# A change to a kernel

A Trainium2 kernel in Tile for eight cores. Each change is traced through the code before it is run; then its result is given, and at the end why.

## The inputs

From the reference program:

~~~python
D_MODEL = 1024
BATCH = 1
SEQ = 256
DEPTH = 2
GRID_W = 64
HEAD_DIM = 64
RMS_EPS = 1e-6
NEG_INF = -1e30
Q_BLOCK = 128
A_HEADS = 4
NA_ROWS_MAX = 8
NA_COLS = 16
B_HEADS = 4
DILATED_BRANCHES = ((128, 1), (512, 4), (2048, 16))
C_HEADS = 8
C_KV_HEADS = 2
ROPE_THETA = 10000.0
A_W = A_HEADS * HEAD_DIM
B_W = B_HEADS * HEAD_DIM
C_W = C_HEADS * HEAD_DIM
C_KV_W = C_KV_HEADS * HEAD_DIM
MIX_W = A_W + B_W + C_W
IN_SPLITS = (A_W, A_W, A_W, B_W, B_W, B_W, C_W, C_KV_W, C_KV_W)
IN_COLS = sum(IN_SPLITS)
N_GROUPS = 4
EXPERTS_PER_GROUP = 8
N_EXPERTS = N_GROUPS * EXPERTS_PER_GROUP
TOP_K_IN_GROUP = 2
D_EXPERT = 512
MOE_BLOCK = 256
kernel_name = "hybrid_na_dilated_gqa_hiermoe_encoder"
_drawn_inputs = setup_float32
def setup_float32(seed: int = 0) -> dict:
    key = jax.random.key(0)
    ks = jax.random.split(key, 16)
    f32 = jnp.float32
    nrm = jax.random.normal
    return {
        "x": nrm(ks[0], (BATCH, SEQ, D_MODEL), f32),
        "norm1_g": 1.0 + 0.05 * nrm(ks[1], (DEPTH, D_MODEL), f32),
        "w_in": nrm(ks[2], (DEPTH, D_MODEL, IN_COLS), f32) * D_MODEL ** -0.5,
        "qk_norm_g": 1.0 + 0.05 * nrm(ks[3], (DEPTH, 3, 2, HEAD_DIM), f32),
        "na_rpb": 0.1 * nrm(ks[4], (DEPTH, A_HEADS, 2 * NA_ROWS_MAX - 1, 2 * NA_COLS - 1), f32),
        "mix_norm_g": 1.0 + 0.05 * nrm(ks[5], (DEPTH, MIX_W), f32),
        "w_out": nrm(ks[6], (DEPTH, MIX_W, D_MODEL), f32) * MIX_W ** -0.5,
        "norm2_g": 1.0 + 0.05 * nrm(ks[7], (DEPTH, D_MODEL), f32),
        "w_router_group": nrm(ks[8], (DEPTH, D_MODEL, N_GROUPS), f32) * D_MODEL ** -0.5,
        "b_router_group": 0.01 * nrm(ks[9], (DEPTH, N_GROUPS), f32),
        "w_router_expert": nrm(ks[10], (DEPTH, D_MODEL, N_EXPERTS), f32) * D_MODEL ** -0.5,
        "b_router_expert": 0.01 * nrm(ks[11], (DEPTH, N_EXPERTS), f32),
        "w_gate": nrm(ks[12], (DEPTH, N_EXPERTS, D_MODEL, D_EXPERT), f32) * D_MODEL ** -0.5,
        "w_up": nrm(ks[13], (DEPTH, N_EXPERTS, D_MODEL, D_EXPERT), f32) * D_MODEL ** -0.5,
        "w_down": nrm(ks[14], (DEPTH, N_EXPERTS, D_EXPERT, D_MODEL), f32) * D_EXPERT ** -0.5,
    }
def setup_float32(seed=0):
    import zlib
    import numpy as np
    out = dict(_drawn_inputs(seed))
    spreads = {}
    factors = {'b_router_group': 5.938, 'b_router_expert': 3.823}
    for name, (base, spread) in spreads.items():
        noise = np.random.default_rng([zlib.crc32(name.encode()), seed]).standard_normal(out[name].shape)
        drawn = base * np.exp(spread * noise) if base else spread * noise
        out[name] = jnp.asarray(drawn.astype(out[name].dtype))
    for name, factor in factors.items():
        out[name] = (out[name] * factor).astype(out[name].dtype)
    return out
def setup_inputs():
    return {k: jnp.asarray(v).astype(jnp.bfloat16) for k, v in setup_float32(0).items()}
~~~

## The kernel

This version passes the check below. Parts that the changes do not touch are left out, as marked.

~~~python
import contextlib
import ml_dtypes
import numpy as np
import concourse.bass as bass
import concourse.tile as tile
from concourse import mybir
BF = mybir.dt.bfloat16
F32 = mybir.dt.float32
I32 = mybir.dt.int32
U32 = mybir.dt.uint32
ALU = mybir.AluOpType
ACT = mybir.ActivationFunctionType
X = mybir.AxisListType.X
XY = mybir.AxisListType.XY
ALLC = ("core_a", "core_b", "hbm")
ENG4 = (mybir.EngineType.PE, mybir.EngineType.Activation, mybir.EngineType.DVE, mybir.EngineType.Pool)
PUMP = ((12, 8, 35, 1), (2, 13, 7, 99))
W1 = (21, 0)
PAD = (14, 0)
GROUPS = [list(range(8))]
EPS = 1e-6
CAP = 96
def input_shard_spec():
    return {
        "x": (None, None, ALLC),
        "norm1_g": (None, ALLC),
        "norm2_g": (None, ALLC),
        "w_out": (None, None, ALLC),
        "w_router_group": (None, ALLC, None),
        "w_router_expert": (None, ALLC, None),
        "w_gate": (None, ALLC, None, None),
        "w_up": (None, ALLC, None, None),
        "w_down": (None, ALLC, None, None),
    }
def _pack(cols, dt):
    off, out, o = {}, [], 0
    for k, v in cols.items():
        off[k] = (o, v.shape[1])
        o += v.shape[1]
        out.append(np.broadcast_to(v, (128, v.shape[1])))
    return np.concatenate(out, 1).astype(dt), off
# ... lines 42 to 58 left out
def _const_bf():
    p = np.arange(128)
    cols = {}
    cols["ident"] = np.eye(128)
    cols["tri"] = (p[:, None] < p[None, :]).astype(np.float32)
    cols["ones"] = np.ones((128, 128))
    cols["iota"] = np.arange(288.0)[None]
    return _pack(cols, ml_dtypes.bfloat16)
def _core_tables():
# ... lines 68 to 70 left out
    for core in range(8):
        for j in range(2):
            q = 128 * j + p
            if core < 4:
# ... lines 75 to 78 left out
                b = np.where(ok, 0.0, -1e30)
            else:
                h = core - 4
                slope = 2.0 ** (-8.0 * (h + 1) / 4)
# ... lines 83 to 100 left out
def kernel(tc, ins, outs):
# ... lines 102 to 110 left out
    with contextlib.ExitStack() as ctx:
        const = ctx.enter_context(tc.sbuf_pool(name="const", bufs=1))
        wexp = ctx.enter_context(tc.sbuf_pool(name="wexp", bufs=5))
        wattn = ctx.enter_context(tc.sbuf_pool(name="wattn", bufs=2))
        ex = ctx.enter_context(tc.sbuf_pool(name="ex", bufs=1))
        sb = ctx.enter_context(tc.sbuf_pool(name="sb", bufs=1))
        sm = ctx.enter_context(tc.sbuf_pool(name="sm", bufs=1))
        psm = ctx.enter_context(tc.psum_pool(name="psm", bufs=4))
        psg = ctx.enter_context(tc.psum_pool(name="psg", bufs=1))
        pst = ctx.enter_context(tc.psum_pool(name="pst", bufs=2))
        gub = [psg.tile([128, 512], F32, name=f"gub{i}") for i in range(2)]
        for g in gub:
            nc.vector.memset(g[:], 0.0)
        def mmt(shape, dt=F32, name="mmt"):
            return psm.tile(shape, dt, tag="mm", name=name)
        def tt(shape, dt=F32, name="tt"):
            return pst.tile(shape, dt, tag="t", name=name)
        cf = const.tile([128, cf_np.shape[1]], F32, name="cf")
        cb = const.tile([128, cb_np.shape[1]], BF, name="cb")
        def CF(k):
            o, n = cf_off[k]
            return cf[:, o:o + n]
        def CB(k):
            o, n = cb_off[k]
            return cb[:, o:o + n]
        ident = CB("ident")
        xin = const.tile([128, 2, 128], BF, name="xin")
# ... lines 138 to 140 left out
        gnb = const.tile([128, 4], BF, name="gnb")
# ... lines 142 to 146 left out
        def after(i, name):
            tc.add_manual_dep(i.ins, name, mybir.DependencyInfo(mybir.DependencyClass.Sync, mybir.DependencyReason.DATA), reason="pace")
        def small(out, in_):
            small_q.append((out, in_))
        last = [None]
        def flush(n=99):
            for o, i_ in small_q[:n]:
                last[0] = nc.sync.dma_start(out=o, in_=i_)
            del small_q[:n]
        def bulk(out, in_, pace=True):
            i = nc.sync.dma_start(out=out, in_=in_)
            if gate[0] is not None:
                after(i, gate[0])
                gate[0] = None
            if pace and len(bulk_q) >= depth[0]:
                after(i, bulk_q[-depth[0]].ins.name)
            bulk_q.append(i)
            flush(1)
        win_t, wout_t, gqk_t, rp_t, wr_t, rb_t, g2_t = [], [], [], [], [], [], []
        def load_win(l):
            win = wattn.tile([128, 8, 384], BF, name="win", bufs=1)
            win_t.append(win)
            w = ins["w_in"][l].rearrange("(k p) n -> p k n", p=128)
            ab = (pid // 4) * 768 + (pid % 4) * 64
            starts = [ab, pid * 64 + 1536, ab + 256, (pid // 4) * 64 + 2048, ab + 512, (pid // 4) * 64 + 2176]
            for i, s in enumerate(starts):
                bulk(win[:, :, 64 * i:64 * i + 64], w[:, :, bass.ds(s, 64)], pace=l > 0)
                yield
        def load_small(l):
            gq = wattn.tile([128, 4, 64], BF, name="gq")
# ... lines 177 to 180 left out
            rp = wattn.tile([128, 2, 256], BF, name="rp")
# ... lines 182 to 187 left out
        def load_small2(l):
            wrb = wattn.tile([128, 36], BF, name="wrb")
# ... lines 190 to 192 left out
            rbb = wattn.tile([128, 40], BF, name="rbb")
            nc.gpsimd.memset(rbb[:], -3e38)
            small(rbb[:, 0:4], ins["b_router_group"][l:l + 1, :].broadcast_to([128, 4]))
            small(rbb[:, 8:40], ins["b_router_expert"][l:l + 1, :].broadcast_to([128, 32]))
            rb_t.append(rbb)
            g2 = wattn.tile([128, 128], BF, name="g2")
            small(g2[:], ins["norm2_g"][l:l + 1, :].broadcast_to([128, 128]))
            g2_t.append(g2)
        def load_wout(l):
            wo = wattn.tile([128, 8, 128], BF, name="wo")
            wout_t.append(wo)
            for s in range(2):
                bulk(wo[64 * s:64 * s + 64, :, :], ins["w_out"][l, 512 * s:512 * s + 512, :].rearrange("(r d) n -> d r n", d=64))
                yield
        wts = [[[None] * 3 for _ in range(4)] for _ in range(2)]
        def load_w(l, e, kind, halves=False):
            name = ("wg", "wu", "wd")[kind]
            dst = wexp.tile([128, 4, 1024] if kind == 2 else [128, 8, 512], BF, name=name)
            wts[l][e][kind] = dst
            kk = dst.shape[1]
            v = ins[("w_gate", "w_up", "w_down")[kind]][l, e].rearrange("(k p) n -> p k n", p=128)
            for hh in range(4):
                ks, ns = slice(hh * kk // 4, (hh + 1) * kk // 4), slice(None)
                if halves:
                    ks, ns = slice(2 * (hh % 2), 2 * (hh % 2) + 2), slice(512 * (hh // 2), 512 * (hh // 2) + 512)
                bulk(dst[:, ks, ns], v[:, ks, ns])
                yield
# ... lines 220 to 241 left out
        def pump(n, ins_=None, d=5):
            depth[0] = d
            if ins_ is not None:
                gate[0] = ins_.ins.name
            for _ in range(n):
                if next(pieces, pieces) is pieces:
                    assert not small_q
                    break
        tab = const.tile([128, 1152], BF, name="tab")
        flip = tab[:, 1024:1152]
        iot = const.tile([128, 8], U32, name="iot")
        mg = const.tile([128, 2], BF, name="mg")
# ... lines 254 to 258 left out
        for _ in range(4):
# ... lines 260 to 264 left out
        for _ in win0:
# ... lines 266 to 275 left out
        rel = const.tile([128, 1], F32, name="rel")
        blk = const.tile([128, 2], F32, name="blk")
# ... lines 278 to 280 left out
        nhalf = const.tile([128, 8], F32, name="nhalf")
        nc.vector.memset(nhalf[:], -0.5)
        gn = const.tile([128, 4], F32, name="gn")
        mgf = const.tile([128, 2], F32, name="mgf")
        hTall = ex.tile([128, 8, 256], BF, name="hTall")
        OTall = ex.tile([128, 8, 256], BF, name="OTall")
        h2all = ex.tile([128, 8, 256], BF, name="h2all")
        yrc = [ex.tile([128, 8, 128], BF, name=f"yrc{j}") for j in range(2)]
        lga = [ex.tile([128, 8, 82], F32, name="lga")] * 2
        s1a = [ex.tile([128, 9, 2], F32, name=f"s1a{l}") for l in range(2)]
        for l in range(2):
            nc.vector.memset(s1a[l][:, 8], EPS)
        s2a = [ex.tile([128, 8, 4], F32, name=f"s2a{l}") for l in range(2)]
        hTj = [hTall[:, 4 * j:4 * j + 4, :].rearrange("p a (b c) -> p (a b) c", b=2) for j in range(2)]
        OTj = [OTall[:, 4 * j:4 * j + 4, :].rearrange("p a (b c) -> p (a b) c", b=2) for j in range(2)]
        oall = hTj
        shared = [h2all, *yrc, lga[0], *s2a]
        AG = "R p f -> S p R f"
        x2 = sb.tile([128, 2, 128], F32, name="x2")
        neg1 = const.tile([128, 2], F32, name="neg1")
        nc.vector.memset(neg1[:], -1.0)
        eps2 = const.tile([128, 2, 2], F32, name="eps2")
        nc.vector.memset(eps2[:, :, 0], EPS / 4)
        nc.vector.memset(eps2[:, :, 1], EPS / 8)
        with tc.collective(replica_groups=GROUPS, shared_outs=[t[:] for t in shared] + [t[:, 0:8] for t in s1a] + hTj + OTj, sems=23) as cc, \
                tc.manual_schedule(engines={*ENG4, mybir.EngineType.SP}):
            sems = cc.sems
            def send(dst, src, sem):
                cc.remote_dma_broadcast_einops(dst, src, remote_sem=sem, repeat=AG)
            def recv(dst, sem):
                cc.wait_inc(sem, 16, acquire=[dst])
            def powm(r, v, shape):
                nh = nhalf[:, 0:int(np.prod(shape[1:]))]
                if len(shape) == 3:
                    nh = nh.rearrange("p (a b) -> p a b", a=shape[1])
                nc.gpsimd.tensor_tensor(r, v, nh, ALU.pow)
            def warm(n, early=False):
                src = xin[:].rearrange("p a b -> p (a b)") if early else cb[:, 0:384]
                for _ in range(n):
                    nc.tensor.matmul(gub[0][:, 0:src.shape[1]], lhsT=ident, rhs=src, start=True, stop=True)
            iw = sb.tile([128, 2, 136], BF, name="iw")
            identf = sb.tile([128, 128], F32, name="identf")
            nc.gpsimd.tensor_copy(identf[:], ident)
            nc.gpsimd.tensor_copy(iw[:, :, 0:128], ident.unsqueeze(1).broadcast_to([128, 2, 128]))
            tabs = []
            def gain_tables(l, engs):
                eng = engs[0]
                gq = gqk_t[l]
                gtab = sb.tile([128, 2, 4, 64], F32, name="gtab")
                gsin = sb.tile([128, 2, 2, 64], F32, name="gsin")
                gs = sb.tile([128, 4, 64], F32, name="gs")
                eng.tensor_scalar(gs[:, 0:2, :], gq[:, 0:2, :], 0.125, None, ALU.mult)
                eng.tensor_copy(gs[:, 2:4, :], gq[:, 2:4, :])
                gc = gs[:, 1:4:2, :]
                gv = gc.rearrange("p q (a s f) -> p q a s f", a=2, s=2)
                for j in range(2):
                    eng = engs[j]
                    eng.tensor_copy(gtab[:, j, 0:4:2, :], gs[:, 0:4:2, :])
                    eng.tensor_tensor(gtab[:, j, 1:4:2, :], gc,
                                            CF("cos")[:, 64 * j:64 * j + 64].unsqueeze(1).broadcast_to([128, 2, 64]), ALU.mult)
                    sv = CF("sin")[:, 64 * j:64 * j + 64].rearrange("p (a s f) -> p a s f", a=2, s=2)
                    ov = gsin[:, j].rearrange("p q (a s f) -> p q a s f", a=2, s=2)
                    for s in range(2):
                        eng.tensor_tensor(ov[:, :, :, s, :], gv[:, :, :, 1 - s, :],
                                                sv[:, :, s, :].unsqueeze(1).broadcast_to([128, 2, 2, 16]), ALU.mult)
                tabs.append((gtab, gsin))
            x1T = None
            for l in range(2):
                S = sems[10 * l:10 * l + 10]
                xgT = sb.tile([128, 256], BF, name="xgT")
                ss1 = sm.tile([128, 2], F32, name="ss1")
                if l == 0:
# ... lines 353 to 357 left out
                    for j in range(2):
                        js = slice(128 * j, 128 * j + 128)
                        nc.vector.tensor_scalar(xgT[:, js], pxf[:, js], gn[:, 0:1], None, ALU.mult)
                        send(hTj[j], xgT[:, js], S[8 * j])
                    nc.gpsimd.tensor_copy(x2[:], xin[:])
                else:
                    for j in range(2):
                        recv(yrc[j][:], Sp[6 + j])
                        js = slice(128 * j, 128 * j + 128)
                        if j == 0:
                            pxs = sm.tile([128, 128], F32, name="pxs", tag="junk")
                            nc.vector.tensor_reduce(pxs[:], yrc[0][:].rearrange("p r t -> p t r"), X, ALU.add)
                        else:
                            pxs = mmt([128, 128], name="px")
                            for R in range(8):
                                nc.tensor.matmul(pxs[:], lhsT=ident, rhs=yrc[1][:, R, :], start=(R == 0), stop=(R == 7))
                        i = nc.vector.scalar_tensor_tensor(xgT[:, js], pxs[:], gn[:, 1:2], x1gT[:, js], ALU.mult, ALU.add)
                        send(hTj[j], xgT[:, js], S[8 * j])
                    pump(PUMP[1][0], i, 2)
                    x2 = sb.tile([128, 2, 128], F32, name="x2")
                    for j in range(2):
                        px = tt([128, 128], name="pxn")
                        for R in range(8):
                            nc.tensor.matmul(px[:], lhsT=yrc[j][:, R, :], rhs=ident, start=(R == 0), stop=(R == 7))
                        nc.vector.tensor_tensor(x2[:, j], px[:], x1[:, j], ALU.add)
                for j in range(2):
                    jk1 = sm.tile([128, 128], F32, name="jk1", tag="junk")
                    nc.scalar.activation(jk1[:], (x2 if l else xin)[:, j], ACT.Square, scale=1.0 / 32, accum_out=ss1[:, j:j + 1])
                send(s1a[l][:, 0:8], ss1[:], S[1])
                if l:
                    pump(PUMP[1][1], nc.gpsimd.memset(rel[:], 0.0))
                warm(W1[l], l == 0)
                pps, sqs = [], []
                for j in range(2):
                    recv(hTj[j], S[8 * j])
                    pp = mmt([128, 256], name="proj")
                    for R in range(8):
                        nc.tensor.matmul(pp[:], lhsT=hTj[j][:, R, :], rhs=win_t[l][:, R, 0:256],
# ... lines 396 to 398 left out
                for j in range(2):
                    for R in range(8):
                        nc.tensor.matmul(pv_[:, j], lhsT=hTj[j][:, R, :], rhs=win_t[l][:, R, 256:384],
                                         start=(R == 0), stop=(R == 7))
                sca = [mmt([128, 256], name=f"scA{j}") for j in range(2)]
                for j in range(2):
                    nc.tensor.matmul(sca[j][:], lhsT=ident, rhs=tab[:, 256 * j:256 * j + 256], start=True, stop=False)
                    nc.tensor.matmul(sca[j][:], lhsT=flip, rhs=rp_t[l][:, j, :], start=False, stop=False)
                    nc.tensor.matmul(sca[j][:], lhsT=ident, rhs=tab[:, 512 + 256 * j:768 + 256 * j], start=False, stop=False)
                warm(4)
                recv(s1a[l][:, 0:8], S[1])
                v1 = sm.tile([128, 2], F32, name="v1")
                ev1 = sm.tile([128, 2], F32, name="ev1")
                i = nc.vector.tensor_reduce(v1[:], s1a[l][:].rearrange("p r j -> p j r"), X, ALU.add)
                nc.vector.tensor_scalar(ev1[:], v1[:], EPS, None, ALU.mult)
                r1 = sm.tile([128, 2], F32, name="r1")
                powm(r1[:], v1[:], [128, 2])
                if l == 0:
                    gain_tables(0, (nc.vector, nc.gpsimd))
                gtab, gsin = tabs[l]
                qkT = sb.tile([128, 2, 2, 128], BF, name="qkT")
                V = sb.tile([128, 2, 128], BF, name="V")
                r4s, uns = [], []
                def norm_a(j):
                    sq = sm.tile([128, 4, 64], F32, name="sqp", tag="s1k", bufs=4)
                    nc.scalar.activation(sq[:].rearrange("p a b -> p (a b)"), pps[j][:, 0:256], ACT.Square)
                    ss4 = sm.tile([128, 4], F32, name="ss4", bufs=2)
                    nc.vector.tensor_reduce(ss4[:], sq[:], X, ALU.add)
                    r4 = sm.tile([128, 4], F32, name="r4", bufs=2)
                    r4v = sm.tile([128, 4], F32, name="r4v", bufs=2)
                    nc.vector.tensor_scalar(r4v[:], ss4[:], 1.0 / 64, ev1[:, j:j + 1], ALU.mult, ALU.add)
                    powm(r4[:], r4v[:], [128, 4])
                    r4s.append(r4)
                def rope(j):
                    un = sm.tile([128, 4, 64], F32, name="un", tag="s1k", bufs=4)
                    ppv = pps[j][:, 0:256].rearrange("p (i d) -> p i d", i=4)
                    nc.vector.tensor_tensor(un[:], ppv, gtab[:, j], ALU.mult)
                    cs = sm.tile([128, 2, 64], F32, name="cs", bufs=2)
                    pv = ppv[:, 1:4:2, :].rearrange("p q (a s f) -> p q a s f", a=2, s=2)
                    csv = cs[:].rearrange("p q (a s f) -> p q a s f", a=2, s=2)
                    gsv = gsin[:, j].rearrange("p q (a s f) -> p q a s f", a=2, s=2)
                    for s in range(2):
                        nc.vector.tensor_tensor(csv[:, :, :, s, :], pv[:, :, :, 1 - s, :], gsv[:, :, :, s, :], ALU.mult)
                    uns.append((un, cs))
                def rope_add(j):
                    un, cs = uns[j]
                    nc.vector.tensor_tensor(un[:, 1:4:2, :], un[:, 1:4:2, :], cs[:], ALU.add)
                def norm_b(j):
                    qk = sm.tile([128, 4, 64], BF, name="qk", bufs=2)
                    nc.vector.tensor_tensor(qk[:], uns[j][0][:], r4s[j][:].unsqueeze(2).broadcast_to([128, 4, 64]), ALU.mult)
                    pq = tt([128, 2, 128], BF, name="pq")
                    for i in range(2):
                        nc.tensor.transpose(pq[:, i, :], qk[:].rearrange("p a b -> p (a b)")[:, 128 * i:128 * i + 128], ident)
                    return pq
# ... lines 453 to 456 left out
                if l == 0:
                    nc.gpsimd.tensor_copy(mgf[:], mg[:])
                for j in range(2):
                    nc.scalar.activation(V[:, j, :], pv_[:, j], ACT.Copy, scale=r1[:, j:j + 1])
# ... lines 461 to 467 left out
                warm(2)
                scc = [mmt([128, 256], name=f"scC{j}") for j in range(2)]
                sc = [sca[0][:], sca[1][:], scc[0][:], scc[1][:]]
                for s in range(2):
# ... lines 472 to 475 left out
                nm = sm.tile([128, 4], F32, name="nm")
                lsum = sm.tile([128, 4], F32, name="lsum")
                rl = sm.tile([128, 4], F32, name="rl")
                PP = sb.tile([128, 2048], BF, name="PP", tag="A4")
                P = PP[:, 0:1024].rearrange("p (a b) -> p a b", a=4)
                PT = PP[:, 1024:2048].rearrange("p (a b c) -> p a b c", a=4, b=2)
# ... lines 482 to 487 left out
                OT = sb.tile([128, 256], BF, name="OT")
                sqo = sb.tile([128, 256], F32, name="sq1")
# ... lines 490 to 502 left out
                for j in range(2):
                    op = mmt([128, 128], name=f"op{j}")
                    for s in range(2):
                        for jk in range(2):
# ... lines 507 to 520 left out
                sso = sm.tile([128, 4], F32, name="sso")
# ... lines 522 to 524 left out
                if l == 0:
                    nc.gpsimd.tensor_copy(gn[:, 2:4], gnb[:, 2:4])
                wrg = sm.tile([128, 40], F32, name="wrg")
                nc.gpsimd.memset(wrg[:], 0.0)
                nc.gpsimd.tensor_scalar(wrg[:, 0:4], wr_t[l][:, 0:4], gn[:, 2 + l:3 + l], None, ALU.mult)
                nc.gpsimd.tensor_scalar(wrg[:, 8:40], wr_t[l][:, 4:36], gn[:, 2 + l:3 + l], None, ALU.mult)
                warm(8)
                accab = mmt([128, 2, 2, 128], name="accab")
                accc = mmt([128, 2, 128], name="accc")
                for j in range(2):
                    recv(OTj[j], S[2 + 7 * j])
                    for R in range(8):
                        nc.tensor.matmul(accab[:, j, R // 4, :], lhsT=OTj[j][0:64, R, :], rhs=wout_t[l][0:64, R, :],
# ... lines 538 to 540 left out
                warm(6)
                recv(s2a[l][:], S[3])
                gv_ = sm.tile([128, 2, 3], F32, name="gv")
                s2v = s2a[l][:].rearrange("p (g r) (j s) -> p s j g r", g=2, s=2)
# ... lines 545 to 547 left out
                rg = sm.tile([128, 2, 3], F32, name="rg")
                for j in range(2):
                    powm(rg[:, j], gv_[:, j], [128, 3])
                x1 = sb.tile([128, 2, 128], F32, name="x1")
                ta = sm.tile([128, 2, 128], F32, name="ta", tag="s1k", bufs=4)
                tb = sm.tile([128, 2, 128], F32, name="tb", tag="s1k", bufs=4)
                tcc = sm.tile([128, 2, 128], F32, name="tcc", tag="s1k", bufs=4)
                h2u = sb.tile([128, 2, 128], BF, name="h2u")
                lgp = sm.tile([128, 2, 41], F32, name="lgp")
                junk = sm.tile([128, 128], F32, name="junk")
                px1 = tt([128, 256], name="px1")
                x1T = sb.tile([128, 256], F32, name="x1T")
                for j in range(2):
                    nc.scalar.activation(tcc[:, j], accc[:, j], ACT.Copy, scale=rg[:, j, 2:3])
                def x1_a(j):
                    nc.vector.scalar_tensor_tensor(ta[:, j], accab[:, j, 0], rg[:, j, 0:1], x2[:, j], ALU.mult, ALU.add)
                def x1_b(j):
                    nc.vector.scalar_tensor_tensor(tb[:, j], accab[:, j, 1], rg[:, j, 1:2], ta[:, j], ALU.mult, ALU.add)
                def x1_c(j):
                    nc.vector.tensor_tensor(x1[:, j], tcc[:, j], tb[:, j], ALU.add)
                x1_a(0)
                x1_b(0)
# ... lines 570 to 572 left out
                x1_c(1)
                nc.vector.tensor_tensor(h2u[:], x1[:], g2_t[l][:].unsqueeze(1).broadcast_to([128, 2, 128]), ALU.mult)
                pl = tt([128, 2, 40], name="pl")
                for j in range(2):
                    nc.tensor.transpose(px1[:, 128 * j:128 * j + 128], x1[:, j], identf[:])
                    nc.scalar.copy(x1T[:, 128 * j:128 * j + 128], px1[:, 128 * j:128 * j + 128])
                    nc.scalar.activation(junk[:], x1[:, j], ACT.Square, scale=1.0 / 32, accum_out=lgp[:, j, 40:41])
                for j in range(2):
                    nc.tensor.matmul(pl[:, j, :], lhsT=x1T[:, 128 * j:128 * j + 128], rhs=wrg[:], start=True, stop=True)
# ... lines 582 to 585 left out
                warm(30)
                recv(lga[l][:], S[5])
                lgv = lga[l][:].rearrange("p r (j f) -> p j f r", j=2)
                v2 = sm.tile([128, 2], F32, name="v2")
                i = nc.vector.tensor_reduce(v2[:], lgv[:, :, 40, :], X, ALU.add)
                pump(PUMP[l][l + 2], i, 5)
                r2 = sm.tile([128, 2], F32, name="r2")
                powm(r2[:], v2[:], [128, 2])
                lgs = sm.tile([128, 2, 40], F32, name="lgs")
                nc.vector.tensor_reduce(lgs[:], lgv[:, :, 0:40, :], X, ALU.add)
                recv(h2all[:], S[4])
                h2nt = sb.tile([128, 2048], BF, name="h2n", tag="A4")
                h2n = h2nt[:].rearrange("p (j r c) -> p j r c", j=2, r=8)
                for j in range(2):
                    nc.scalar.activation(h2n[:, j], h2all[:, :, 128 * j:128 * j + 128], ACT.Copy, scale=r2[:, j:j + 1])
                lg = sm.tile([128, 2, 40], F32, name="lg")
                for j in range(2):
                    nc.vector.scalar_tensor_tensor(lg[:, j], lgs[:, j], r2[:, j:j + 1], rb_t[l][:], ALU.mult, ALU.add)
                g8v = sm.tile([128, 2, 8], F32, name="g8v")
                g8i = sm.tile([128, 2, 8], U32, name="g8i")
                for j in range(2):
                    nc.vector.max(g8v[:, j], lg[:, j, 0:8])
                for j in range(2):
                    nc.vector.max_index(g8i[:, j], g8v[:, j], lg[:, j, 0:8])
                pen = sm.tile([128, 2, 4], F32, name="pen")
                nc.vector.tensor_tensor(pen[:], iot[:, 4:8].unsqueeze(1).broadcast_to([128, 2, 4]),
                                        g8i[:, :, 0:1].broadcast_to([128, 2, 4]), ALU.not_equal)
                em = sm.tile([128, 2, 4, 8], F32, name="em")
                nc.vector.scalar_tensor_tensor(em[:], pen[:].unsqueeze(3).broadcast_to([128, 2, 4, 8]), -1e30,
                                               lg[:, :, 8:40].rearrange("p j (a b) -> p j a b", a=4), ALU.mult, ALU.add)
                emf = em[:].rearrange("p j a b -> p j (a b)")
                e8v = sm.tile([128, 2, 8], F32, name="e8v")
                e8i = sm.tile([128, 2, 8], U32, name="e8i")
                for j in range(2):
                    nc.vector.max(e8v[:, j], emf[:, j])
                for j in range(2):
                    nc.vector.max_index(e8i[:, j], e8v[:, j], emf[:, j])
                eq = sm.tile([128, 2, 2, 4], F32, name="eq")
                nc.vector.tensor_tensor(eq[:], iot[:, 0:4].unsqueeze(1).unsqueeze(1).broadcast_to([128, 2, 2, 4]),
                                        e8i[:, :, 0:2].unsqueeze(3).broadcast_to([128, 2, 2, 4]), ALU.is_equal)
                M = sm.tile([128, 2, 4], BF, name="M")
                nc.vector.tensor_tensor(M[:], eq[:, :, 0], eq[:, :, 1], ALU.add)
                Mn = sm.tile([128, 2, 4], BF, name="Mn")
                nc.vector.tensor_scalar(Mn[:], M[:], 1.0, 1024.0, ALU.subtract, ALU.mult)
                pr = tt([128, 3, 4], name="pr")
                for j in range(2):
                    nc.tensor.matmul(pr[:, 2], lhsT=CB("ones"), rhs=M[:, j], start=(j == 0), stop=(j == 1))
                nc.tensor.matmul(pr[:, 0], lhsT=CB("tri"), rhs=M[:, 0], start=True, stop=False)
                nc.tensor.matmul(pr[:, 0], lhsT=ident, rhs=Mn[:, 0], start=False, stop=True)
                nc.tensor.matmul(pr[:, 1], lhsT=CB("tri"), rhs=M[:, 1], start=True, stop=False)
                nc.tensor.matmul(pr[:, 1], lhsT=CB("ones"), rhs=M[:, 0], start=False, stop=False)
                nc.tensor.matmul(pr[:, 1], lhsT=ident, rhs=Mn[:, 1], start=False, stop=True)
                warm(3)
                rk = sb.tile([128, 3, 4], F32, name="rk")
                nc.vector.tensor_copy(rk[:], pr[:])
                cnt = sb.tile([128, 8], I32, name="cnt")
                def onehot(dst, es, o, w):
                    n = len(range(4)[es])
                    nc.vector.tensor_tensor(dst, CB("iota")[:, o:o + w].unsqueeze(1).unsqueeze(1).broadcast_to([128, 2, n, w]),
                                            rk[:, 0:2, es].unsqueeze(3).broadcast_to([128, 2, n, w]), ALU.is_equal)
                O1 = sb.tile([128, 2, 4 * CAP], BF, name="O1")
                O1m = O1[:, :, 0:256].rearrange("p j (e c) -> p j e c", e=4)
                O1o = O1[:, :, 256:384].rearrange("p j (e c) -> p j e c", e=4)
                onehot(O1m[:, :, 0:2, :], slice(0, 2), 0, 64)
                nc.vector.tensor_reduce(cnt[:, 4:5], rk[:, 2, :], X, ALU.max)
                onehot(O1o[:], slice(0, 4), 64, 32)
                nc.vector.tensor_scalar(cnt[:, 5:6], cnt[:, 4:5], 64, CAP, ALU.max, ALU.min)
                onehot(O1m[:, :, 2:4, :], slice(2, 4), 0, 64)
                ngm = sm.tile([128, 2], F32, name="ngm")
                nc.gpsimd.tensor_scalar(ngm[:], g8v[:, :, 0], -1.0, None, ALU.mult)
                dl = sm.tile([128, 2], F32, name="dl")
                nc.gpsimd.tensor_tensor(dl[:], e8v[:, :, 1], e8v[:, :, 0], ALU.subtract)
                gex = sm.tile([128, 2, 4], F32, name="gex")
                gsum = sm.tile([128, 2], F32, name="gsum")
                for j in range(2):
                    nc.scalar.activation(gex[:, j], lg[:, j, 0:4], ACT.Exp, bias=ngm[:, j:j + 1], accum_out=gsum[:, j:j + 1])
                ed = sm.tile([128, 2], F32, name="ed")
                nc.scalar.activation(ed[:], dl[:], ACT.Exp)
                den = sm.tile([128, 2], F32, name="den")
                nc.gpsimd.tensor_scalar(den[:], ed[:], 2.0, 2.0, ALU.mult, ALU.add)
                nc.gpsimd.tensor_tensor(den[:], den[:], gsum[:], ALU.mult)
                ww = sm.tile([128, 2, 2], F32, name="ww")
                nc.gpsimd.tensor_tensor(ww[:, :, 0], den[:], neg1[:], ALU.pow)
                nc.gpsimd.tensor_tensor(ww[:, :, 1], ww[:, :, 0], ed[:], ALU.mult)
                wq = sm.tile([128, 2, 2, 4], F32, name="wq")
                nc.gpsimd.tensor_tensor(wq[:], eq[:], ww[:].unsqueeze(3).broadcast_to([128, 2, 2, 4]), ALU.mult)
                W = sb.tile([128, 2, 4], F32, name="W")
                nc.gpsimd.tensor_tensor(W[:], wq[:, :, 0], wq[:, :, 1], ALU.add)
                Whl = iw[:, :, 128:136].rearrange("p j (e h) -> p j e h", e=4)
                nc.gpsimd.tensor_copy(Whl[:, :, :, 0], W[:])
                nc.gpsimd.tensor_tensor(Whl[:, :, :, 1], W[:], Whl[:, :, :, 0], ALU.subtract)
                nc.gpsimd.tensor_copy(cnt[:, 0:4], rk[:, 2, :])
                if l == 0:
                    x1gT = sb.tile([128, 256], F32, name="x1gT", tag="sq1")
                    nc.gpsimd.tensor_scalar(x1gT[:], x1T[:], gn[:, 1:2], None, ALU.mult)
                def gather(pgx, ov, h):
                    for R in range(4 * h, 4 * h + 4):
                        for j in range(2):
                            nc.tensor.matmul(pgx[:, R - 4 * h, :], lhsT=h2n[:, j, R, :], rhs=ov(j),
                                             start=(j == 0), stop=(j == 1))
                def gate_up(e, xg, w, hb):
                    wg, wu, _ = wts[l][e]
                    hh = sm.tile([128, 4, w], BF, name=f"hh{w}", bufs=hb)
                    for half_ in range(2):
                        gu = gub[half_][:, 0:4 * CAP].rearrange("p (a b c) -> p a b c", a=2, b=2)
                        for gi, wt in enumerate((wg, wu)):
                            for f2 in range(2):
                                ft = 2 * half_ + f2
                                for k in range(8):
                                    lw = wt[:, k, 128 * ft:128 * ft + 128]
                                    if w == CAP:
                                        nc.tensor.matmul(gu[:, gi, f2, :].shape_from_register(shp), lhsT=lw,
                                                         rhs=xg[:, k, :].shape_from_register(shp), start=(k == 0), stop=(k == 7))
                                    else:
                                        nc.tensor.matmul(gu[:, gi, f2, 0:w], lhsT=lw, rhs=xg[:, k, :], start=(k == 0), stop=(k == 7))
                        th = sm.tile([128, 2, CAP], F32, name="th", bufs=2)
                        nc.scalar.activation(th[:, :, 0:w], gu[:, 0, :, 0:w], ACT.Tanh, scale=0.5)
                        sg = sm.tile([128, 2, CAP], F32, name="sg", bufs=2)
                        nc.vector.scalar_tensor_tensor(sg[:, :, 0:w], th[:, :, 0:w], 1.0, gu[:, 0, :, 0:w], ALU.add, ALU.mult)
                        nc.vector.tensor_tensor(hh[:, 2 * half_:2 * half_ + 2, :], sg[:, :, 0:w], gu[:, 1, :, 0:w], ALU.mult)
                    return hh
                def down(e, hh, ws):
                    wd = wts[l][e][2]
                    py = tt([128, 512], name="py")
                    for ft in range(4):
                        for n in range(2):
                            nc.tensor.matmul(py[64 * n:64 * n + 64, :], lhsT=hh[:, ft, 0:64], rhs=wd[:, ft, 512 * n:512 * n + 512],
                                             start=(ft == 0), stop=(ft == 3), skip_group_check=True)
                    yb = sm.tile([128, 512], BF, name="yb", tag="ybq", bufs=6)
                    nc.scalar.activation(yb[:], py[:], ACT.Copy, scale=ws)
                    return yb
                xga = sb.tile([128, 32 * CAP], BF, name="xga", tag="B6")
                xgv = xga[:].rearrange("p (e r c) -> p e r c", e=4, r=8)
                xgs = [xgv[:, e] for e in range(4)]
                def gather_s(o, es, cs):
                    for h in range(2):
                        pgx = mmt([128, 4, 128], name="pgx")
                        gather(pgx, lambda j: O1[:, j, o:o + 128], h)
                        src = pgx[:].rearrange("p r (e c) -> p e r c", c=cs.stop - cs.start)
                        dst = xgv[:, es, 4 * h:4 * h + 4, cs]
                        if h == 0:
                            nc.vector.tensor_copy(dst, src)
                        else:
                            nc.scalar.copy(dst, src)
                gather_s(0, slice(0, 2), slice(0, 64))
                n_max = nc.tensor.value_load(cnt[0:1, 5:6], min_val=64, max_val=CAP)
                shp = nc.tensor.shape_register(l)
                mv = nc.tensor.move_shape([shp], [[(1, n_max)]])
                gather_s(256, slice(0, 4), slice(64, CAP))
                gather_s(128, slice(2, 4), slice(0, 64))
                Sc = sb.tile([128, 3, 2, 128], BF, name="Sc")
                Ws = sb.tile([128, 3], F32, name="Ws")
                def slots(q):
                    psx = mmt([128, 2, 136], name="psx")
                    for j in range(2):
                        nc.tensor.matmul(psx[:, j, :], lhsT=O1[:, j, 128 * q:128 * q + 128], rhs=iw[:, j, :], start=True, stop=True)
                    nc.scalar.copy(Sc[:, q], psx[:, :, 0:128])
                    w, e0 = (64, 2 * q) if q < 2 else (32, 0)
                    for i in range(128 // w):
                        nc.vector.tensor_reduce(Ws[w * i:w * i + w, q:q + 1], psx[w * i:w * i + w, :, 128 + 2 * (e0 + i):130 + 2 * (e0 + i)], XY, ALU.add)
                hhs = [gate_up(0, xgs[0], CAP, 4)]
                slots(0)
                hhs.append(gate_up(1, xgs[1], CAP, 4))
                slots(1)
                def down_mm(q, n, py, fts):
                    w, e0, o = (64, 2 * q, 0) if q < 2 else (32, 0, 64)
                    for ft in fts:
                        for i in range(128 // w):
                            nc.tensor.matmul(py[w * i:w * i + w, :], lhsT=hhs[e0 + i][:, ft, o:o + w],
                                             rhs=wts[l][e0 + i][2][:, ft, 512 * n:512 * n + 512],
                                             start=(ft == 0), stop=(ft == 3), skip_group_check=True)
                def down_ev(q, n, py):
                    yb = sm.tile([128, 512], BF, name="ybq", bufs=6)
                    if n == 0:
                        nc.scalar.activation(yb[:], py[:], ACT.Copy, scale=Ws[:, q:q + 1])
                    else:
                        nc.vector.tensor_scalar(yb[:], py[:], Ws[:, q:q + 1], None, ALU.mult)
                    return yb
                def down_q(q, n, py):
                    down_mm(q, n, py, range(4))
                    return down_ev(q, n, py)
                def scat(q, n, yb, start, stop, js=(0, 1)):
                    if l == 0:
                        for b in range(4):
                            nc.tensor.matmul(ys[2 * n + b // 2][:, 256 * (b % 2):256 * (b % 2) + 256], lhsT=yb[:, 128 * b:128 * b + 128],
                                             rhs=Sc[:, q].rearrange("p j t -> p (j t)"), start=start and b % 2 == 0, stop=stop,
                                             skip_group_check=True)
                        return
                    for j in js:
                        nc.tensor.matmul(ys[2 * j + n][:], lhsT=Sc[:, q, j, :], rhs=yb[:], start=start, stop=stop)
                hhs.append(gate_up(2, xgs[2], CAP, 4))
                slots(2)
                hhs.append(gate_up(3, xgs[3], CAP, 4))
                if l == 0:
                    yq = {}
                    ys = [mmt([128, 512], name=f"ys{i}") for i in range(4)]
                    for n in range(2):
                        pys = [tt([128, 512], name="py"), tt([128, 512], name="py"), gub[n]]
                        for fh in range(2):
                            for q in range(3):
# ... lines 786 to 788 left out
                        for q in range(3):
                            yb = sm.tile([128, 512], BF, name="ybq", bufs=6)
                            if q != 1:
                                nc.scalar.activation(yb[:], pys[q][:], ACT.Copy, scale=Ws[:, q:q + 1])
                            else:
                                nc.vector.tensor_scalar(yb[:], pys[q][:], Ws[:, q:q + 1], None, ALU.mult)
                            yq[q, n] = yb
                    for q in range(3):
                        scat(q, 1, yq[q, 1], q == 0, q == 2)
                else:
                    ys = [mmt([128, 512], name=f"ys{i}") for i in range(4)]
                    yq = {}
                    for n in range(2):
                        for q in range(3):
                            py = tt([128, 512], name="py") if q < 2 else gub[n]
                            down_mm(q, n, py, range(4))
                            yb = sm.tile([128, 512], BF, name="ybq", bufs=6)
                            if q != 1:
                                nc.scalar.activation(yb[:], py[:], ACT.Copy, scale=Ws[:, q:q + 1])
                            else:
                                nc.vector.tensor_scalar(yb[:], py[:], Ws[:, q:q + 1], None, ALU.mult)
                            yq[q, n] = yb
                            if n and q == 0:
                                scat(0, 0, yq[0, 0], True, False)
                                scat(1, 0, yq[1, 0], False, False)
                            elif n and q == 1:
                                scat(2, 0, yq[2, 0], False, True)
                    for q in range(3):
                        scat(q, 1, yq[q, 1], q == 0, q == 2)
                def extra(e, b):
                    Ox = sm.tile([128, 2, 1, 64], BF, name="Ox")
                    onehot(Ox[:], slice(e, e + 1), CAP + 64 * b, 64)
                    xg = sm.tile([128, 8, 64], BF, name="xgx", tag="s1k", bufs=4)
                    for h in range(2):
                        pgx = tt([128, 4, 64], name="pgxx")
                        gather(pgx, lambda j: Ox[:, j, 0, :], h)
                        nc.vector.tensor_copy(xg[:, 4 * h:4 * h + 4, :], pgx[:])
                    hh = gate_up(e, xg, 64, 1)
                    psx = tt([128, 2, 128], BF, name="psxx")
                    Scx = sm.tile([128, 2, 128], BF, name="Scx")
                    for j in range(2):
                        for n in range(2):
                            nc.tensor.transpose(psx[64 * n:64 * n + 64, j, :], Ox[:, j, 0, :], ident)
                    nc.vector.tensor_copy(Scx[:], psx[:])
                    psw = tt([128, 2], name="pswx")
                    for n in range(2):
                        for j in range(2):
                            nc.tensor.matmul(psw[64 * n:64 * n + 64, :], lhsT=Ox[:, j, 0, :], rhs=Whl[:, j, e, :],
                                             start=(j == 0), stop=(j == 1), skip_group_check=True)
                    Wx = sm.tile([128, 1], F32, name="Wx")
                    nc.vector.tensor_reduce(Wx[:], psw[:], X, ALU.add)
                    yb = down(e, hh, Wx[:])
                    if l == 0:
                        for b in range(8):
                            n, o = b // 4, 128 * (b % 4)
                            nc.tensor.matmul(ys[b // 2][:, 256 * (b % 2):256 * (b % 2) + 256], lhsT=yb[64 * n:64 * n + 64, o:o + 128],
                                             rhs=Scx[64 * n:64 * n + 64].rearrange("p j t -> p (j t)"),
                                             start=False, stop=True, skip_group_check=True)
                        return
                    for j in range(2):
                        for n in range(2):
                            nc.tensor.matmul(ys[2 * j + n][:], lhsT=Scx[64 * n:64 * n + 64, j, :], rhs=yb[64 * n:64 * n + 64, :],
                                             start=False, stop=True, skip_group_check=True)
                mx = nc.values_load(cnt[0:1, 4:5], engines=ENG4, min_val=0, max_val=256)
                with tc.If(mx > CAP, preferred_fallthrough_block=False):
                    warm(PAD[l])
                    for e in range(4):
                        ce = nc.values_load(cnt[0:1, e:e + 1], engines=ENG4, min_val=0, max_val=256)
                        with tc.If(ce > CAP, preferred_fallthrough_block=False):
                            extra(e, 0)
                            with tc.If(ce > CAP + 64, preferred_fallthrough_block=False):
                                extra(e, 1)
                                extra(e, 2)
                yTt = sb.tile([128, 32 * CAP], BF, name="yT", tag="B6")
                yT = yTt[:, 0:2048].rearrange("p (j s c) -> p j s c", s=8, j=2)
                for j in range(2):
                    if l == 0:
                        for i in range(4):
                            src = ys[i][:].rearrange("p (s t) -> p s t", s=2)[:, :, 128 * j:128 * j + 128]
                            if i < 2:
                                nc.vector.tensor_copy(yT[:, j, 2 * i:2 * i + 2, :], src)
                            else:
                                nc.scalar.copy(yT[:, j, 2 * i:2 * i + 2, :], src)
                    else:
                        nc.vector.tensor_copy(yT[:, j, 0:4, :], ys[2 * j][:].rearrange("p (s c) -> p s c", s=4))
                        nc.scalar.copy(yT[:, j, 4:8, :], ys[2 * j + 1][:].rearrange("p (s c) -> p s c", s=4))
                    cc.remote_dma_broadcast_einops(yrc[j][:], yTt[:, 1024 * j:1024 * j + 1024], remote_sem=S[6 + j],
                                                   rearrange="R p (S f) -> S p R f")
                Sp = S
                if l == 0:
                    pump(PUMP[0][3], nc.gpsimd.memset(rel[:], 0.0))
                    gain_tables(1, (nc.gpsimd, nc.gpsimd))
                else:
                    ob = sb.tile([128, 2, 128], BF, name="ob")
                    recv(yrc[0][:], S[6])
                    po = sm.tile([128, 128], F32, name="po", tag="junk")
                    nc.vector.tensor_reduce(po[:], yrc[0][:].rearrange("p r c -> p c r"), X, ALU.add)
                    nc.vector.tensor_tensor(ob[:, 0], po[:], x1[:, 0], ALU.add)
                    recv(yrc[1][:], S[7])
                    pA = sm.tile([128, 2, 128], F32, name="pA", tag="s1k", bufs=4)
                    pB = sm.tile([128, 128], F32, name="pB", tag="s1k", bufs=4)
                    nc.gpsimd.tensor_tensor(pA[:], yrc[1][:, 4:6, :], yrc[1][:, 6:8, :], ALU.add)
                    send(oall[0], ob[:, 0], sems[20])
                    nc.gpsimd.tensor_tensor(pB[:], pA[:, 0], pA[:, 1], ALU.add)
                    po = sm.tile([128, 128], F32, name="po", tag="junk")
                    nc.vector.tensor_reduce(po[:], yrc[1][:, 0:4, :].rearrange("p r c -> p c r"), X, ALU.add)
                    nc.vector.tensor_tensor(po[:], po[:], x1[:, 1], ALU.add)
                    nc.vector.tensor_tensor(ob[:, 1], po[:], pB[:], ALU.add)
                    for h in range(2):
                        hs = slice(64 * h, 64 * h + 64)
                        send(oall[1][hs], ob[hs, 1], sems[21 + h])
                    recv(oall[0], sems[20])
                    nc.sync.dma_start(out=out[0, 0:128, :].rearrange("p (r c) -> p r c", r=8), in_=oall[0])
                    for h in range(2):
                        hs = slice(64 * h, 64 * h + 64)
                        recv(oall[1][hs], sems[21 + h])
                        eng = nc.scalar if h == 0 else nc.sync
                        eng.dma_start(out=out[0, 128 + 64 * h:192 + 64 * h, :].rearrange("p (r c) -> p r c", r=8), in_=oall[1][hs])
~~~

## The check

Each version is built for the chip and then run in the instruction-level simulator with its race detector on. The run must end, and the outputs must be finite and agree with the reference within bounds. A version can fail by a data race, a semaphore race, a deadlock, NaN or inf, wrong values, a read of memory that it has not written, or a refusal by the build. The simulator fills memory that was never written with NaN and refuses most reads of bytes that still belong to an earlier tile. Tile gives a tile its slot at its first write; tiles of one tag take their slots in the order in which the code first writes them, while other ready work may be reordered; a deadlock over slots is found when the kernel is built. The race detector takes semaphore waits and drains, with what follows from them, as order. Queue order serves between TensorE's matmuls and transposes, except in the row-tile case below; on another engine it does not order a compute instruction's write after an earlier compute instruction's read, whatever the distance. It also counts as data races, when nothing orders them, two engines on one PSUM bank and 32-partition quadrant, reads included; two matmuls from different row tiles of one tiling mode into one bank and quadrant; and two Pool instructions in which different Q7 cores both read or both write the same 16 partitions, the cores being counted from each operand's start partition. A wait on an engine's compute instruction covers its earlier compute instructions. Most reads of SBUF or PSUM bytes last written under another tensor's name are refused, padding included.

## Change 1, to the kernel above

~~~diff
--- before.py
+++ after.py
@@ -687,7 +687,8 @@
                     wg, wu, _ = wts[l][e]
                     hh = sm.tile([128, 4, w], BF, name=f"hh{w}", bufs=hb)
                     for half_ in range(2):
-                        gu = gub[half_][:, 0:4 * CAP].rearrange("p (a b c) -> p a b c", a=2, b=2)
+                        gt = mmt([128, 512], name="gu") if w == CAP else gub[half_]
+                        gu = gt[:, 0:4 * CAP].rearrange("p (a b c) -> p a b c", a=2, b=2)
                         for gi, wt in enumerate((wg, wu)):
                             for f2 in range(2):
                                 ft = 2 * half_ + f2
~~~

### Trace

1. The diff has one hunk, in `gate_up`. For `w == CAP`, `gu` becomes a view of `mmt([128, 512], name="gu")`: one fp32 bank per partition, pool `psm`, tag "mm", 4 slots, a new tile per half. For `w == 64`, reached from `extra`, `gub[half_]` stays. Columns 0..383 are viewed as (a=2, b=2, c=96). Semaphores, SBUF tiles and operands are otherwise unchanged.

2. Space: `psm` has 4 one-bank slots, `psg` 2 and `pst` 2, which makes 8 banks. The new tile joins an existing tag with a shape already used there (`ys`), so nothing grows.

3. Slots: does the extra demand on "mm" lock? The order of first writes is six `pgx`, then gu (e0 h0), gu (e0 h1), psx (0), gu, gu, psx (1), and so on to gu (e3 h1), then four `ys`. Each gu is last read by `nc.vector.tensor_tensor(hh[...], sg[...], gu[:, 1, ...], ALU.mult)`, which needs that half's matmuls and Tanh and the VectorE instruction that writes `sg`, and no later mm tile. Each psx is last read by its copy and the `Ws` reductions. Every holder frees without needing a later mm tile, and `ys` comes after all gu. In `extra`, `ys` still holds the four slots, yet w is 64 there and `gub` is used. The slot suspicion closes.

4. Bank order: PE writes gu, ScalarE and VectorE read it. The tile's own dependencies order these within the tile, and the slot release orders the next tile. The four groups (gi, f2) share one bank; each runs k = 0..7 to its end before the next `start=(k == 0)`. The PSUM page of the Trainium skill says that such a start clears bits over the bank, not data; finished groups therefore keep their sums.

5. Which columns does PE write? For w = CAP the output is `gu[:, gi, f2, :].shape_from_register(shp)`, with `mv = nc.tensor.move_shape([shp], [[(1, n_max)]])`. `n_max` is loaded from `cnt[0:1, 5:6]`, which is `nc.vector.tensor_scalar(cnt[:, 5:6], cnt[:, 4:5], 64, CAP, ALU.max, ALU.min)`. So each 96-column block gets columns 0..n_max-1, with n_max between 64 and 96.

6. Which columns are read? `nc.scalar.activation(th[:, :, 0:w], gu[:, 0, :, 0:w], ACT.Tanh, scale=0.5)` takes all 96 columns of both f2 blocks. The two VectorE instructions also take `0:w` with w = 96. At n_max = 64, columns 64..95 of each block are read without any matmul having written them in this tile.

7. What covered these columns before? `for g in gub: nc.vector.memset(g[:], 0.0)` wrote the whole of both persistent tiles, and every later write went under the same tile. The new gu has no memset; its only writers are the register-shaped matmuls. The tail therefore holds what the slot's former tile left.

8. Who left it? Before the first gu the mm tiles are the `pgx` of three `gather_s` calls, two each, `[128, 4, 128]`, each fully written over 512 columns. The first gu takes a slot emptied by one of them or by an earlier mm tile. Its columns 64..95 then carry bytes last written under another tile's name.

9. Can n_max be 96 everywhere, so that the tail vanishes? `cnt[:, 4:5]` is the maximum of `rk[:, 2, :]`, the token counts of this core's four experts. There are 256 tokens with two experts each: 512 assignments over 32 experts, 16 on average. All eight cores at 96 would need at least 8 * 96 = 768 assignments, more than 512. So at least one core has n_max < 96 in each layer, whatever the routing; with near-even logits 64 is the likely value on most. The exact core ids in `iot` come from lines not printed, but the count holds for any split of the 32 experts.

10. Middle and last trips: e = 1 and 2 at half 0 and 1, and e = 3 at half 1, use the same register and the same read width. The operand `xg` is no problem: `gather_s` fills 0..63 and 64..95 of each expert. In layer 1 the same gap returns.

11. Weighing: slots, banks and accumulation close. The fault is the 96-wide Tanh read of a fresh tile that PE filled only to n_max. It is met in layer 0, expert 0, half 0 on any core below 96, on every schedule. The read is expected to be refused before a value can propagate, so NaN or wrong values come second. The forecast is a read of another tile's data.

Verdict before the run: it reads memory that it has not written, or goes out of bounds (chance of passing: 3 in 100).

### Result

The version read memory that it had not written, or went out of bounds.

~~~text
concourse.bass_interp.WorkerFailure: Worker process crashed during simulation: 1 (exit code 1), 2 (exit code 1), 3 (exit code 1), 4 (exit code 1), 5 (exit code 1), 6 (exit code 1), 7 (exit code 1), 8 (exit code 1)
Worker 1 raised RuntimeError: Attempt to read data for psum tensor gu_795 (id: 29) accessed memory that's potentially conflicting with
- pgx_752 (line 125, id: 25)
(The other workers' errors are in this exception's `raised`, and on stderr.)
~~~

## Trying a fix

Steps 6 to 8 found this fault: worker 1's message names `gu_795` (id 29) as the tensor read and `pgx_752` (line 125, id 25) as the former owner. Each fresh tile needs defined columns from `n_max` to 95, so a memset must come before its matmuls.

~~~diff
--- before.py
+++ after.py
@@ -689,4 +689,6 @@
                     for half_ in range(2):
                         gt = mmt([128, 512], name="gu") if w == CAP else gub[half_]
+                        if w == CAP:
+                            nc.vector.memset(gt[:], 0.0)
                         gu = gt[:, 0:4 * CAP].rearrange("p (a b c) -> p a b c", a=2, b=2)
                         for gi, wt in enumerate((wg, wu)):
~~~

The memset writes all 512 columns under the new name, so the 96-wide reads find zeros past `n_max`. It becomes the tile's first write, in unchanged slot order, and waits only for earlier readers, so no deadlock or extra bank arises. The matmuls start after it and overwrite their columns through `start=(k == 0)`. The remaining risk is a missing wait between VectorE's earlier read of the slot and the memset, which seems small. Chance of passing: 90 in 100.

The patched version passed the check.

The run confirms that defining the tail closes the refused read; it was not on a chip. The patch cures the fault and keeps the rotating tiles. The code puts the memset for half 1 after half 0's `hh` multiply on VectorE, so the next matmuls likely wait for that. "waits only for earlier readers" is too narrow: a slot's release depends on all its accessors, matmuls included.

## Why change 1 failed

The rule that decides the case is the check's own: most reads of SBUF or PSUM bytes last written under another tensor's name are refused. Before the change, `nc.vector.memset(g[:], 0.0)` over both persistent `gub` tiles had defined every column that the fixed-width reads take.

On a chip the stale tail would be finite data of earlier mm tiles (`pgx` for the first gu) passing elementwise into `hh` columns from n_max up. Those slots carry `Sc` and `Ws` of zero when no token ranks there, so by the code the product would be zero; likely only the checker objects (not run).

The trace in hindsight. Steps 5 to 7 decided it, and step 8 foresaw the foreign owner. Step 9's bound recounts: 256 * 2 = 512 assignments against 8 * 96 = 768, so some core lies below 96; it left `iot` open without needing it. The first run settles that the read is refused before any value spreads; all eight workers crashed, though only worker 1's text is shown. That every core had n_max below 96 is likely, not shown. The patched version's pass bears out that slots, banks and accumulation close, as steps 3 and 4 held.

To carry over. When a persistent, once-cleared PSUM tile is replaced by a rotating one, compare the columns that register-shaped matmuls write with the fixed width that later instructions read.
